# A change to a kernel

A Trainium2 kernel in raw Bass. Each change is traced through the code before it is run; then its result is given, and at the end why.

## The inputs

From the reference program:

~~~python
D_MODEL = 1024
BATCH = 1
SEQ = 256
DEPTH = 1
DEC_BATCH = 8
DEC_SEQ = 8
PAST_LEN = 1024
PAGE_SIZE = 128
HEAD_DIM = 64
N_FOX_HEADS = 8
N_MOBA_HEADS = 8
FOX_WIDTH = N_FOX_HEADS * HEAD_DIM
MOBA_WIDTH = N_MOBA_HEADS * HEAD_DIM
IN_WIDTH = 3 * FOX_WIDTH + N_FOX_HEADS + 3 * MOBA_WIDTH
FOX_QBLOCK = 128
MOBA_BLOCK = 256
MOBA_TOPK = 3
MOBA_QCHUNK = 16
T5_BUCKETS = 32
T5_MAX_DIST = 128
N_GROUPS = 4
EXPERTS_PER_GROUP = 8
N_EXPERTS = N_GROUPS * EXPERTS_PER_GROUP
TOPK_IN_GROUP = 2
D_EXPERT = D_MODEL // 4
MOE_ROW_BLOCK = 128
RMS_EPS = 1e-6
kernel_name = 'hymba_fox_moba_hmoe_decode_step'
~~~

The reference program's inputs, by name, type and shape:

~~~text
x_prompt: float32 [1, 256, 1024]
x_sample: float32 [8, 8, 1024]
cache_fox_k: float32 [1, 80, 128, 8, 64]
cache_fox_v: float32 [1, 80, 128, 8, 64]
cache_fox_logf: float32 [1, 80, 128, 8]
cache_moba_k: float32 [1, 80, 128, 8, 64]
cache_moba_v: float32 [1, 80, 128, 8, 64]
page_table: int32 [8, 8]
c_prompt: float32 [1, 1024]
c_sample: float32 [8, 1024]
w_ada: float32 [1, 1024, 6144]
b_ada: float32 [1, 6144]
g_attn: float32 [1, 1024]
w_in: float32 [1, 1024, 3080]
b_forget: float32 [1, 8]
g_out_fox: float32 [1, 512]
g_out_moba: float32 [1, 512]
t5_bias: float32 [32, 8]
w_out: float32 [1, 1024, 1024]
g_ffn: float32 [1, 1024]
w_router_group: float32 [1, 1024, 4]
b_router_group: float32 [1, 4]
w_router_expert: float32 [1, 1024, 32]
b_router_expert: float32 [1, 32]
w1: float32 [1, 32, 1024, 256]
w3: float32 [1, 32, 1024, 256]
w2: float32 [1, 32, 256, 1024]
g_final: float32 [1024]
~~~

## The kernel

This version passes the check below. Parts that the changes do not touch are left out, as marked.

~~~python
from contextlib import ExitStack
import numpy as np
import concourse.bass as bass
from concourse import mybir
F32 = mybir.dt.float32
I32 = mybir.dt.int32
U32 = mybir.dt.uint32
ALU = mybir.AluOpType
ACT = mybir.ActivationFunctionType
AX = mybir.AxisListType
P = 128
D = 1024
KC = D // P
NP = 256
NB = 8
NQ = 8
NS = NB * NQ
NT = NP + NS
TILES = [(0, P), (P, P), (2 * P, NS)]
# ... lines 20 to 29 left out
NE = NG * EPG
DE = 256
FC = DE // P
BLK = 64
ASSIGN = 2 * NT
SORTED = ASSIGN + BLK
MAXOV = (ASSIGN - 1) // BLK
BUCKETS = 32
# ... lines 38 to 49 left out
NLATE = P
# ... lines 51 to 54 left out
def make_constants():
    c = np.zeros((P, NCONST + NEARLY + NLATE), np.float32)
    k, m = np.arange(P)[:, None], np.arange(P)[None, :]
    def put(name, v):
        a, b = CONST[name]
        c[:, a:b] = v
    put("ident", k == m)
    put("ones", 1.0)
    put("suf_lo", (k // 32 == m // 32) & (k > m))
    put("suf_page", k // 32 > m // 32)
    head, group, query = 2 * (m // 32) + m // 8 % 2, m // 16 % 2, m % 8
    put("pick", np.where(k < 64, (group == 0) & (k % 8 == head), (group == 1) & (k % 64 == 8 * head + query)))
    put("pick_own", (k < 64) & (k % 8 == query))
    seq = np.arange(NB)[None, :]
    put("of_seq", (k >= 64) | (k // 8 == seq))
    put("of_seq_own", (k < 64) & (k // 8 == seq))
    put("moba_neg", np.where(k // 16 % 2 == 1, NEG, 0.0))
    put("causal", np.where(np.arange(2 * P)[None, :] <= P + k, 0.0, NEG))
    j, q = np.arange(P)[:, None], np.arange(NS)[None, :]
    put("own_mask", np.where((j // NQ == q // NQ) & (q <= j), 0.0, NEG))
    put("neg_prefix", np.where((j // NQ == q // NQ) & (j <= q), -1.0, 0.0))
    put("before", k < m)
    put("block_no", np.array([[1, 2, 3, 4]]))
    put("iota32", np.arange(NE)[None, :])
    put("iota_ov", np.arange(MAXOV)[None, :])
    put("lane", k % 32)
    put("row_no", k % BLK)
# ... lines 82 to 88 stand in the diff
    half = BUCKETS // 2
    large = half + (np.log(np.maximum(dist, 1).astype(np.float32) / half) / np.float32(np.log(P / half))
                    * half).astype(np.int32)
    bucket = np.where(dist < half, dist, np.minimum(large, BUCKETS - 1))
# ... lines 93 to 96 left out
def trunk_kernel(nc, ins, outs):
# ... lines 98 to 105 left out
    scr_h = nc.dram_tensor("scr_h", (NT, D), F32).ap()
    scr_g = nc.dram_tensor("scr_g", (NSEQ, D), F32).ap()
    scr_y = nc.dram_tensor("scr_y", (ASSIGN + MAXOV * BLK, D), F32).ap()
    y_halves = scr_y[0:ASSIGN, :].rearrange("r (h n) -> (r h) n", h=2)
    with ExitStack() as ctx:
# ... lines 111 to 114 left out
        RS = 3
        SLOT = 8 * D
# ... lines 117 to 119 left out
        slot = [ring[:, i * SLOT:(i + 1) * SLOT] for i in range(RS)]
        eplace = [3, 2, 1, 0]
        eslot = [ring[:, i * ESLOT:(i + 1) * ESLOT] for i in eplace]
        work = sb("work", [P, 19456])
# ... lines 124 to 138 left out
        def const(name, rows=P):
            a, b = CONST[name]
            return cst[0:rows, a:b] if a < NCONST else early[0:rows, a - NCONST:b - NCONST]
# ... lines 142 to 157 left out
        def region(a, n):
            return work[:, a:a + n]
# ... lines 160 to 197 left out
        y_st = region(14848, D).rearrange("p (a n) -> p a n", a=2)
# ... lines 199 to 202 left out
        y_a = region(0, 3 * D).rearrange("p (t d) -> p t d", t=3)
        y_b3 = [region(3072, D), region(4096, D), region(17408, D)]
        small = sb("small", [P, 640])
# ... lines 206 to 214 left out
        rt = sb("rt", [P, 254])
# ... lines 216 to 228 left out
        wt = rt[:, 174:180].rearrange("p (a t) -> p a t", a=2)
        ids = rt[:, 180:186].rearrange("p (a t) -> p a t", a=2)
        poss = rt[:, 192:198].rearrange("p (a t) -> p a t", a=2)
        ss_f = rt[:, 198:201]
        ei8 = sb("ei8", [P, 3, 8], U32)
        posu = sb("posu", [P, 6], U32)
        y_row = sb("y_row", [P, NE], U32)
        row_tok = sb("row_tok", [P, ASSIGN // P], U32)
        NJ = ASSIGN // P
# ... lines 238 to 241 left out
        back_no = region(17264, NLATE)
        whole = region(17248, 6)
        frac = region(17254, 6)
        sel_e = small[:, 108:204].rearrange("p (t n) -> p t n", t=3)
        A = region(16064, 192).rearrange("p (a t n) -> p a t n", a=2, t=3)
        Asum = small[:, 204:300].rearrange("p (t n) -> p t n", t=3)
        rank = small[:, 300:396].rearrange("p (t n) -> p t n", t=3)
        tmp6 = region(15872, 192).rearrange("p (i n) -> p i n", i=6)
        tmp3 = small[:, 396:492].rearrange("p (t n) -> p t n", t=3)
        place_m = small[:, 492:588].rearrange("p (t n) -> p t n", t=3)
        cnt = p_half[:, 0:32]
        start = p_half[:, 32:64]
        extra = p_half[:, 64:96]
        ovb = p_half[:, 96:128]
        rowf = p_half[:, 128:160]
        ov_off = p_half[:, 160:192]
# ... lines 258 to 265 stand in the diff
        mr_s = [rstd[:, NP:], region(18176, NS)]
        e_sig = region(17408, DE).rearrange("p (a n) -> p a n", a=2)
# ... lines 268 to 273 stand in the diff
        assert MAXOV == 9
        ps = [ctx.enter_context(nc.psum_tensor(f"ps{i}", [P, 512], F32)) for i in range(8)]
        ring_in = [sem(f"ring_in{i}") for i in range(RS)]
        k_in = [sem(f"k_in{g}") for g in range(2)]
# ... lines 278 to 281 left out
        out_mm = sem("out_mm")
        table_in, cst_in, c_in, par_in, x_in, small_in = [sem(n) for n in (
            "table_in", "cst_in", "c_in", "par_in", "x_in", "small_in")]
        head_in = sem("head_in")
        y_in = [sem(f"y_in{t}") for t in range(3)]
        names = """fin_x fin_scaled v_row pool_set page_in c_exp ada_half ada_row mod_tp head_tp head_ev x_tp
# ... lines 288 to 293 left out
            lg_ready sel_rdy rank_mm tabs slot idx_mm idx h_out htok_tp htok_ev g2_tp g2_ev sort_tp
            sorted_a sorted_v h_mm h_exp hid hid_tp hid_t y_ev_a y_ev_v y_dma0 y_dma1 ov_in ov_hx ov_h ov_exp
            ov_hid zero_dma fin_sq fin_sqrt fin_v fin_out r_a""".split()
        S = {n: sem(n) for n in names}
# ... lines 298 to 302 left out
        FIRST = HELD + 1
# ... lines 304 to 310 left out
        PROJ = ([(True, 2, j * P, j) for j in range(8)]
# ... lines 312 to 314 left out
        def proj_evac(r):
            transposed, _, _, d = PROJ[r]
# ... lines 317 to 339 left out
        OUT_ROUNDS = ([(m, 0, NP) for m in range(4)] + [(m, 0, NT) for m in range(4, KC)]
# ... lines 341 to 344 left out
        def _(sp):
            sp.dma_start(c_row[0:1, :], c_prompt).then_inc(c_in, 16)
            sp.dma_start(c_row[1:NSEQ, :], c_sample).then_inc(c_in, 16)
# ... lines 348 to 399 left out
            sp.wait_ge(S["sort_tp"], 2 * (ASSIGN // P))
# ... lines 401 to 407 left out
            def load_w2_dyn(e, k, inc):
                if W2_PARTS[k] == 1:
                    sp.dma_start(w2_of[k], expert_at(w2, e, "o (k p) n -> p (o k) n")).then_inc(inc, 16)
                else:
                    for f in range(FC):
                        sp.dma_start(w2_rows[k][f], w2[0, bass.ds(e, 1), f * P:(f + 1) * P, :]
# ... lines 414 to 417 left out
            with sp.Fori(0, (NE - HELD - 2) // HELD) as turn:
                for k in range(HELD):
# ... lines 420 to 423 left out
                    sp.wait_ge(out_mm, turn * HELD + k + 1)
                    load_w2_dyn(e - 2, k, w2_in[k])
            for e in (NE - 2, NE - 1):
                sp.wait_ge(out_mm, e - HELD + 1)
                load_w2(e, place(e)[0])
            sp.wait_ge(out_mm, 26 + 1)
            sp.wait_ge(c_in, 48)
            sp.dma_start(g_prompt, scr_g[0:1, :].partition_broadcast(P).rearrange("p o n -> p (o n)")
                         ).then_inc(par_in, 16)
            sp.dma_start(g_sample[0:NS, :], bass.AP(scr_g.tensor, D, [[D, NB], [0, NQ], [1, D]])
# ... lines 434 to 440 stand in the diff
                    e = sp.value_load(ov_i[0:1, bass.ds(i + MAXOV, 1)], min_val=0, max_val=NE - 1)
# ... lines 442 to 447 stand in the diff
        @block.gpsimd
        def _(pool):
            nc.gpsimd.memset(page_no[:], 0).then_inc(S["pool_set"], 1)
            zeros = work[0:BLK, 9216:9216 + D]
            nc.gpsimd.memset(zeros, 0.0).then_inc(S["pool_set"], 1)
# ... lines 453 to 459 left out
            pool.wait_ge(S["pool_set"], 1)
# ... lines 461 to 467 left out
            pool.indirect_dma_start(logf_pages, None, cache_fox_logf[0].rearrange("r t h -> r (t h)"),
                                    bass.IndirectOffsetOnAxis(page_no[:, 0:1], 0)).then_inc(S["logf_in"], 16)
# ... lines 470 to 478 left out
            pool.wait_ge(S["pool_set"], 2)
            pool.dma_start(scr_y[ASSIGN:, :].rearrange("(j p) d -> p j d", p=BLK),
                           zeros.unsqueeze(1).broadcast_to([BLK, MAXOV, D])).then_inc(S["zero_dma"], 16)
# ... lines 482 to 508 left out
            def load_values(p):
# ... lines 510 to 513 left out
                for g in range(2):
                    load_rows(cache_v[g], slot[1 + p % 2][:, 4096 * g:4096 * g + 4096], p, v_in[p % 2])
# ... lines 516 to 526 left out
            pool.dma_start(back_no, consts[:, NCONST + NEARLY:]).then_inc(small_in, 16)
            for t, (t0, n) in enumerate(TILES):
                pool.wait_ge(S["htok_ev"], 6 + 2 * t)
                pool.dma_start(scr_h[t0:t0 + n, :], h_tok[0:n, t, :]).then_inc(S["h_out"], 16)
            pool.wait_ge(S["idx"], 1)
            pool.wait_ge(S["h_out"], 16 * 3)
            for j in range(NJ):
                pool.indirect_dma_start(h_rows[:, j, :], None, scr_h, bass.IndirectOffsetOnAxis(row_tok[:, j:j + 1], 0)
                                        ).then_inc(rows_in[j][0], 16)
            pool.wait_ge(S["sorted_a"], ASSIGN // P)
            pool.wait_ge(S["sorted_v"], ASSIGN // P)
            pool.wait_ge(S["tabs"], 1)
            def block_columns(e, par, first=False):
                r = pool.value_load(start_i[0:1, bass.ds(e, 1)], min_val=0, max_val=ASSIGN)
                if not first:
                    pool.wait_ge(S["h_mm"], e - 1)
                nc.gpsimd.tensor_copy(h_cur[:, par], h_sort[:, :, bass.ds(r, BLK)]).then_inc(S["hx"], 1)
# ... lines 544 to 572 stand in the diff
            act.dma_start(x_tok[0:NS, 2, :], x_sample.rearrange("b i d -> (b i) d")).then_inc(x_in, 16)
            at = 0
            for v, n in ((b_ada, 48), (g_attn, 8), (g_ffn, 8), (g_out_fox, 4), (g_out_moba, 4)):
                act.dma_start(par_row[at:at + n, :], v[0].rearrange("(a p) -> a p", p=P)).then_inc(par_in, 16)
# ... lines 577 to 579 left out
            for k in range(0, KC, 2):
                act.wait_ge(S["x_tp"], k + 1)
                nc.scalar.copy(xT[:, k, :], ps[k % 4][:, 0:NT]).then_inc(S["x_ev_a"], 1)
# ... lines 583 to 587 left out
            def ada_evac(m):
# ... lines 589 to 591 left out
                nc.scalar.copy(ada_row[m % 2], ps[6 + m % 2][:, 0:256]).then_inc(S["ada_row"], 1)
# ... lines 593 to 597 left out
            def proj_round(r):
                act.wait_ge(S["proj_mm"], r + 1)
                if r == SAMPLE_VALUES[0]:
                    (d0, s0), (d1, s1) = sample_values(r)
                    nc.scalar.copy(d0, s0)
                    nc.scalar.copy(d1, s1).then_inc(S["proj_a"], 1)
# ... lines 604 to 664 left out
            def prompt_turned(n):
# ... lines 666 to 668 left out
                nc.scalar.copy(pr_pt[:, n % 2, :], ps[4 + n % 2][:, 0:384]).then_inc(S["pr_pt"], 1)
# ... lines 670 to 675 left out
            for p in range(9):
# ... lines 677 to 682 left out
                if p == 5:
                    set_queries(1)
                    nc.scalar.copy(k_own[:, 0:PC, :], qkT[:, PC:2 * PC, NP:])
                    nc.scalar.copy(k_own[:, PC:, :], qkT[:, 3 * PC:4 * PC, NP:]).then_inc(S["q_set"], 1)
            def pick(p):
                nc.scalar.activation(pick_b[p % 2], const("pick"), ACT.Copy, scale=const("of_seq")[:, p:p + 1])
                nc.scalar.activation(pick_own_b[p % 2], const("pick_own", NS), ACT.Copy,
                                     scale=const("of_seq_own", NS)[:, p:p + 1]).then_inc(S["pick_set"], 1)
            def turned_keys(p, j0, j1):
                for j in range(j0, j1, 2):
                    act.wait_ge(S["kt_tp"], 16 * p + j + 1)
                    dst, src = key_evac(p, j)
                    nc.scalar.copy(dst, src).then_inc(S["kt_a"], 1)
# ... lines 696 to 705 left out
            def pair_turned(p):
# ... lines 707 to 711 left out
                nc.scalar.copy(p_own, ps[4][0:NS, 0:P]).then_inc(S["p_ev"], 1)
# ... lines 713 to 748 left out
            for r, (k, t0, t1) in enumerate(OUT_ROUNDS):
                act.wait_ge(S["wo_done"], r + 1)
                nc.scalar.activation(sq[:, k, t0:t1], xT[:, k, t0:t1], ACT.Square).then_inc(S["sq2"], 1)
# ... lines 752 to 761 left out
            for r in range(12):
                act.wait_ge(S["htok_tp"], r + 1)
                dst, src = tok_evac(r)
                nc.scalar.copy(dst, src).then_inc(S["htok_ev"], 1)
# ... lines 766 to 770 left out
            for hf in range(2):
                nc.scalar.copy(g2_row[:, 512 * hf:512 * hf + 512], ps[hf][0:NSEQ, :]).then_inc(S["g2_ev"], 1)
            act.wait_ge(S["g2_ev"], 2)
            act.dma_start(scr_g, g2_row).then_inc(c_in, 16)
# ... lines 775 to 778 left out
            def block_exp(e, par, hidden_full, done):
                act.wait_ge(hidden_full, e + 1)
                nc.scalar.activation(e_sig[:, par, :], ps[par][:, 0:P], ACT.Exp, scale=-1.0).then_inc(done, 1)
            def block_turned(e, par):
                act.wait_ge(S["hid_tp"], e + 1)
                nc.scalar.copy(hid_t[:, par, :, :], ps[6][:, 0:P].rearrange("p (f t) -> p f t", f=FC)
                               ).then_inc(S["hid_t"], 1)
            def block_y_act(par, before, done):
                act.wait_ge(out_mm, done)
                if before is not None:
                    act.wait_ge(S[f"y_dma{par}"], before * 16)
                nc.scalar.copy(y_st[0:BLK, par, :], ps[2 + par][0:BLK, :]).then_inc(S["y_ev_a"], 1)
            def store_overflow(i):
                act.wait_ge(S["y_ev_a"], i + NE + 1)
                act.wait_ge(S["y_ev_v"], i + NE + 1)
                for hf in range(2):
                    act.dma_start(scr_y[bass.ds(i * BLK + ASSIGN, BLK), 512 * hf:512 * hf + 512],
                                  y_st[BLK * hf:BLK * hf + BLK, 0, :]).then_inc(S["y_dma0"], 16)
            block_exp(0, 0, S["h_mm"], S["h_exp"])
            def act_step(e):
                block_exp(e, e % 2, S["h_mm"], S["h_exp"])
                block_turned(e - 1, (e - 1) % 2)
                if e >= 2:
                    block_y_act(e % 2, e // 2 - 1 if e >= 4 else None, e - 1)
            for e in range(1, FIRST):
                act_step(e)
            with act.Fori(0, TURNS) as turn:
                for k in range(HELD):
                    e = turn * HELD + FIRST + k
                    par = (FIRST + k) % 2
                    block_exp(e, par, S["h_mm"], S["h_exp"])
                    block_turned(e - 1, 1 - par)
                    block_y_act(par, turn * (HELD // 2) + (FIRST + k) // 2 - 1, e - 1)
            for e in range(LAST, NE):
# ... lines 813 to 819 stand in the diff
                    block_exp(i, 0, S["ov_h"], S["ov_exp"])
                    block_turned(i + NE, 0)
                    act.wait_ge(S["y_dma0"], i * 32 + 16 * (NE // 2))
                    act.wait_ge(out_mm, i + NE + 1)
                    nc.scalar.copy(y_st[0:BLK, 0, :], ps[2][0:BLK, :]).then_inc(S["y_ev_a"], 1)
                    store_overflow(i)
            def final_scale(t):
                n = TILES[t][1]
                act.wait_ge(y_in[t], 32)
                nc.scalar.activation(y_a[0:n, t, :], y_a[0:n, t, :], ACT.Copy, scale=wt[0:n, 0, t:t + 1]
                                     ).then_inc(S["fin_scaled"], 1)
            def final_root(t):
                n = TILES[t][1]
                ss = ss_f[0:n, t:t + 1]
                act.wait_ge(S["fin_x"], t + 1)
                nc.scalar.activation(y_b3[t][0:n, :], x_tok2[0:n, t, :], ACT.Square, accum_out=ss
# ... lines 836 to 841 stand in the diff
                    final_root(t - 1)
            final_root(2)
            act.wait_ge(S["fin_v"], 2)
# ... lines 845 to 852 left out
        def _(v):
            chain = [0]
            def link(ins):
                chain[0] += 1
                ins.then_inc(S["vl"], 1)
                v.wait_ge(S["vl"], chain[0])
            tt, ts, stt = nc.vector.tensor_tensor, nc.vector.tensor_scalar, nc.vector.scalar_tensor_tensor
# ... lines 860 to 862 left out
            link(ts(c_sig, c_sig, 1.0, None, ALU.add))
# ... lines 864 to 866 left out
            bias_rows = work[0:H, 17408:17408 + WROW]
            nc.vector.memset(bias_rows, NEG).then_inc(S["t5_ev"], 1)
            for k in range(1, KC, 2):
                v.wait_ge(S["x_tp"], k + 1)
                nc.vector.tensor_copy(xT[:, k, :], ps[k % 4][:, 0:NT]).then_inc(S["x_ev_v"], 1)
# ... lines 872 to 874 left out
            def inv_rms(dst, src, n):
                ts(dst, src, 1.0 / n, EPS, ALU.mult, ALU.add).then_inc(S["var_done"], 1)
# ... lines 877 to 905 left out
            for k in range(KC):
                a, b = [modT[:, m * KC + k, 0:1] for m in (MOD_SCALE1, MOD_SHIFT1)]
                ts(hT[:, k, 0:NP], hT[:, k, 0:NP], a, b, ALU.mult, ALU.add).then_inc(S["h_done"], 1)
            v.wait_ge(cst_in, 16)
            v.wait_ge(table_in, 16)
            for a in range(4):
                rows = slice(32 * a, 32 * a + 32)
                ts(v_row[rows, :], tables[rows, :].rearrange("p (g a) -> p g a", a=4)[:, :, a], float(PAGE // 4),
                   const("lane")[rows, :], ALU.mult, ALU.add).then_inc(S["v_row"], 1)
            def proj_round(r):
# ... lines 916 to 922 left out
                ts(dst, src, scale, None, ALU.mult).then_inc(S["proj_v"], 1)
# ... lines 924 to 931 left out
            nc.vector.tensor_copy(lfT[:, NT // 2:], ps[4][32:32 + H, 0:NT // 2]).then_inc(S["fg_v"], 1)
            v.wait_ge(S["fg_v"], 1)
            link(ts(lfT[:], lfT[:], bfg[:, 0:1], None, ALU.add))
            stt(az, lfT[:], -1.0, lfT[:], ALU.mult, ALU.max).then_inc(S["fg_v"], 1)
# ... lines 936 to 940 left out
            ts(ez, ez, 1.0, None, ALU.add).then_inc(S["fg_v"], 1)
# ... lines 942 to 1018 left out
            def prompt_max(n):
# ... lines 1020 to 1030 left out
                ts(pr_m[:, n % 4, :], pr_m[:, n % 4, :], -1.0, None, ALU.mult).then_inc(S["pr_max"], 1)
            def prompt_norm(n):
# ... lines 1033 to 1035 left out
                ts(pr_p[n % 4][1], pr_p[n % 4][1], pr_l[:, n % 4, 1:2], None, ALU.mult).then_inc(S["pr_norm"], 1)
# ... lines 1037 to 1060 left out
            def pair_bias(p):
# ... lines 1062 to 1078 left out
                ts(bias5, pen5, top1, None, ALU.subtract).then_inc(S["bias_set"], 1)
# ... lines 1080 to 1085 left out
            def pair_scaled(p):
# ... lines 1087 to 1089 left out
                ts(o_nat, ps[3][:, 0:2 * P], inv1, None, ALU.mult).then_inc(S["o_set"], 1)
# ... lines 1091 to 1100 left out
            for p in range(NB):
# ... lines 1102 to 1116 left out
                if p < 2:
                    v.wait_ge(S["ossq"], p + 1)
                    ts(mr_p[p], ps[5][:, 0:NP], 1.0 / W, EPS, ALU.mult, ALU.add).then_inc(S["var_done"], 1)
                pair_scaled(p)
            pair_output(NB - 1)
            for g in range(2):
                v.wait_ge(S["ossq_s"], g + 1)
                ts(mr_s[g], ps[g][:, 0:NS], 1.0 / W, EPS, ALU.mult, ALU.add).then_inc(S["var_done"], 1)
# ... lines 1125 to 1133 left out
            def out_round(r):
                m, t0, t1 = OUT_ROUNDS[r]
# ... lines 1136 to 1155 left out
            ts(rstd[:, 0:NP], ps[0][:, 0:NP], 1.0 / D, EPS, ALU.mult, ALU.add).then_inc(S["var_done"], 1)
# ... lines 1157 to 1164 left out
            ts(rstd[:, NP:], ps[1][:, 0:NS], 1.0 / D, EPS, ALU.mult, ALU.add).then_inc(S["var_done"], 1)
# ... lines 1166 to 1188 left out
            tt(tex.unsqueeze(2), em8[:, :, 1:2], em8[:, :, 0:1], ALU.subtract).then_inc(S["lg_ready"], 1)
            link(nc.vector.tensor_copy(ids, ei8[:, :, 0:2].rearrange("p t a -> p a t")))
            link(tt(A.rearrange("p a t n -> p (a t) n"), const("iota32").unsqueeze(1).broadcast_to([P, 6, NE]),
                    ids.rearrange("p a t -> p (a t)").unsqueeze(2).broadcast_to([P, 6, NE]), ALU.is_equal))
            link(nc.vector.memset(A[NS:, :, 2, :], 0.0))
            tt(Asum, A[:, 0], A[:, 1], ALU.add).then_inc(S["sel_rdy"], 1)
# ... lines 1195 to 1197 left out
            link(tt(start, start, ps[2][:, 96:128], ALU.subtract))
            link(tt(place_m, rank_ps, start.unsqueeze(1).broadcast_to([P, 3, NE]), ALU.add))
            link(stt(tmp6.rearrange("p (a t) n -> p a t n", a=2), A, 1.0 / P,
                     place_m.unsqueeze(1).broadcast_to([P, 2, 3, NE]), ALU.mult, ALU.mult))
            link(nc.vector.tensor_reduce(frac, tmp6, AX.X, ALU.add))
            link(tt(past, frac.unsqueeze(2).broadcast_to([P, 6, NJ + 1]),
                    const("iota32")[:, 0:NJ + 1].unsqueeze(1).broadcast_to([P, 6, NJ + 1]), ALU.is_ge))
            link(nc.vector.tensor_reduce(whole, past, AX.X, ALU.add))
            link(tt(in_tile, past[:, :, 0:NJ], past[:, :, 1:NJ + 1], ALU.subtract))
            link(tt(frac, frac, whole, ALU.subtract))
            v.wait_ge(small_in, 16 * 7)
            tt(tok_in.rearrange("p (a t) j -> p a t j", a=2), in_tile.rearrange("p (a t) j -> p a t j", a=2),
               const("tok_no").unsqueeze(1).unsqueeze(3).broadcast_to([P, 2, 3, NJ]), ALU.mult)
            tt(at_col, back_no.unsqueeze(1).broadcast_to([P, 6, P]),
               frac.unsqueeze(2).broadcast_to([P, 6, P]), ALU.is_equal).then_inc(S["slot"], 1)
            link(nc.vector.tensor_copy(rank, rank_ps))
            link(nc.vector.tensor_copy(cnt, ps[2][:, 96:128]))
            v.wait_ge(S["idx_mm"], 1)
            nc.vector.tensor_copy(row_tok[:], ps[3][:, 0:NJ]).then_inc(S["idx"], 1)
            link(ts(extra, cnt, float(BLK), None, ALU.is_gt))
            for m in range(2, NT // BLK):
                link(stt(extra, cnt, float(BLK * m), extra, ALU.is_gt, ALU.add))
            link(nc.vector.tensor_tensor_scan(ovb, ones32, extra, 0.0, ALU.mult, ALU.add))
# ... lines 1221 to 1231 stand in the diff
            link(tt(tmp3, tmp3, ov_off.unsqueeze(1).broadcast_to([P, 3, NE]), ALU.mult))
            link(tt(place_m, tmp3, rank, ALU.add))
            link(tt(place_m, place_m, start.unsqueeze(1).broadcast_to([P, 3, NE]), ALU.add))
# ... lines 1235 to 1241 stand in the diff
            link(tt(wt[:, 1, :], wt[:, 1, :], gsum, ALU.mult))
            link(nc.vector.reciprocal(wt[:, 0, :], wt[:, 1, :]))
            link(tt(wt[:, 1, :], wt[:, 0, :], tex, ALU.mult))
            for j in range(NJ):
                v.wait_ge(S["sort_tp"], 2 * j + 2)
                nc.vector.tensor_copy(h_sort[:, 4:8, j * P:(j + 1) * P],
# ... lines 1248 to 1266 stand in the diff
                steps = [lambda: ts(s, s, 1.0, None, ALU.add), lambda: nc.vector.reciprocal(s, s),
                         lambda: tt(s, s, a, ALU.mult), lambda: tt(hid[:, par, :], s, b, ALU.mult)]
                for i, st in enumerate(steps):
                    if i:
                        v.wait_ge(hid_sig, e * 4 + i)
                    st().then_inc(hid_sig, 1)
            def block_y(par, before, done):
                v.wait_ge(out_mm, done)
                if before is not None:
                    v.wait_ge(S[f"y_dma{par}"], before * 16)
                nc.vector.tensor_copy(y_st[BLK:, par, :], ps[2 + par][BLK:, :]).then_inc(S["y_ev_v"], 1)
            def dve_step(e):
                hidden(e, e % 2, S["h_exp"], S["hid"])
                if e >= 2:
# ... lines 1281 to 1286 stand in the diff
                    hidden(e, (FIRST + k) % 2, S["h_exp"], S["hid"])
                    block_y((FIRST + k) % 2, turn * (HELD // 2) + (FIRST + k) // 2 - 1, e - 1)
# ... lines 1289 to 1295 stand in the diff
                    v.wait_ge(S["ov_h"], i + 1)
                    hidden(i, 0, S["ov_exp"], S["ov_hid"])
                    v.wait_ge(out_mm, i + NE + 1)
                    v.wait_ge(S["y_dma0"], i * 32 + 16 * (NE // 2))
                    nc.vector.tensor_copy(y_st[BLK:, 0, :], ps[2][BLK:, :]).then_inc(S["y_ev_v"], 1)
            v.wait_ge(par_in, 16 * 8)
            def final_sum(t):
                n = TILES[t][1]
                a, b, x = y_a[0:n, t, :], y_b3[t][0:n, :], x_tok2[0:n, t, :]
                v.wait_ge(S["fin_scaled"], t + 1)
                link(stt(a, b, wt[0:n, 1, t:t + 1], a, ALU.mult, ALU.add))
                link(tt(a, a, g_of[t][0:n, :], ALU.mult))
                tt(x, x, a, ALU.add).then_inc(S["fin_x"], 1)
            def final_norm(t):
                n = TILES[t][1]
# ... lines 1311 to 1314 left out
                stt(x, x, ss_f[0:n, t:t + 1], gfin[0:n, :], ALU.mult, ALU.mult).then_inc(S["fin_v"], 1)
# ... lines 1316 to 1321 left out
        def _(pe):
            mm, tp = nc.tensor.matmul, nc.tensor.transpose
            pe.wait_ge(cst_in, 16)
            pe.wait_ge(c_in, 32)
# ... lines 1326 to 1374 left out
            tp(ps[5][:, 0:72], par_row, const("ident", 72)[:, 0:72]).then_inc(S["head_tp"], 1)
# ... lines 1376 to 1382 left out
            def forget_gate():
# ... lines 1384 to 1389 left out
                mm(ps[7][0:H, 0:REV + FWD], t5[:], dist_oh, start=True, stop=True).then_inc(S["t5_mm"], 1)
            def key_rows(r):
                g, t = r // 3, r % 3
                t0, n = TILES[t]
# ... lines 1394 to 1440 left out
            def proj_round(r):
# ... lines 1442 to 1448 left out
                for k in range(KC):
# ... lines 1450 to 1459 left out
                    else:
                        t0, n = TILES[d[1]]
# ... lines 1462 to 1618 left out
            mm(ps[2][:, 64:68], pick_b[0], tab_sum, start=True, stop=True).then_inc(S["cb_mm"], 1)
# ... lines 1620 to 1638 left out
            def out_round(r):
                m, t0, t1 = OUT_ROUNDS[r]
# ... lines 1641 to 1669 left out
            def tok_turn(r):
                which, t, hf = TOK_ROUNDS[r]
                src = (xT, hT)[which]
                t0, n = TILES[t]
                if r >= 4:
                    pe.wait_ge(S["htok_ev"], r - 3)
                for c in range(4):
                    last = tp(ps[4 + r % 4][0:n, c * P:(c + 1) * P], src[:, 4 * hf + c, t0:t0 + n], ident)
# ... lines 1678 to 1681 left out
            for k in range(KC):
                pe.wait_ge(S["h2_prompt"], k + 1)
                for t, (t0, n) in enumerate(TILES[0:2]):
                    mm(ps[1 + t][0:n, 0:36], hT[:, k, t0:t0 + n], wr[:, k, :], start=(k == 0), stop=(k == KC - 1))
            pe.wait_ge(S["h2_normed"], KC + 1)
            for k in range(KC):
                last = mm(ps[3][0:NS, 0:36], hT[:, k, NP:], wr[:, k, :], start=(k == 0), stop=(k == KC - 1))
# ... lines 1689 to 1692 left out
            mm(ps[2][:, 0:96], const("before"), Asum, start=True, stop=False)
            mm(ps[2][:, 32:96], ones, Asum[:, 0:2, :], start=False, stop=False)
            mm(ps[2][:, 64:96], ones, Asum[:, 0, :], start=False, stop=True)
            for t in range(3):
                last = mm(ps[2][:, 96:128], ones, Asum[:, t, :], start=(t == 0), stop=(t == 2))
# ... lines 1698 to 1700 left out
                last = tp(ps[k // 4][0:NSEQ, k % 4 * P:(k % 4 + 1) * P], gate2[:, k, :], ident)
            last.then_inc(S["g2_tp"], 1)
            pe.wait_ge(S["g2_ev"], 2)
            pe.wait_ge(S["slot"], 1)
# ... lines 1705 to 1710 stand in the diff
                    pe.wait_ge(S["sorted_a"], j - 1)
                    pe.wait_ge(S["sorted_v"], j - 1)
                for hf in range(2):
                    for k in range(4):
# ... lines 1715 to 1717 left out
            def block_hidden(k, par, done):
                w = w13_of[k]
                for c in range(KC):
                    for f in range(FC):
                        o = ps[par][BLK * f:BLK * f + BLK, 0:DE].rearrange("t (a n) -> t a n", a=2)
                        last = mm(o, h_cur[:, par, c, :], w[:, c, f], start=(c == 0), stop=(c == KC - 1))
                last.then_inc(done, 1)
            def block_turn(par):
                tp(ps[6][:, 0:P], hid[:, par, :], ident).then_inc(S["hid_tp"], 1)
            def block_out(k, par, freed):
                for f in range(FC):
                    for hf in range(2):
                        last = mm(ps[2 + par][BLK * hf:BLK * hf + BLK, :], hid_t[:, par, f, :],
                                  w2_rows[k][f][:, 512 * hf:512 * hf + 512], start=(f == 0), stop=(f == FC - 1))
                last.then_inc(freed, 1)
            def step_hidden(e, par, k, used):
# ... lines 1734 to 1737 left out
                block_hidden(k, par, S["h_mm"])
            def step_out(e, par, k, used):
                pe.wait_ge(S["hid_t"], e + 1)
                pe.wait_ge(w2_in[k], used * 16 * W2_PARTS[k])
                if not (isinstance(e, int) and e < 2):
                    pe.wait_ge(S["y_ev_a"], e - 1)
                    pe.wait_ge(S["y_ev_v"], e - 1)
                block_out(k, par, out_mm)
            def step_turn(e, par):
                pe.wait_ge(S["hid"], e * 4 + 4)
                if not (isinstance(e, int) and e < 1):
                    pe.wait_ge(S["hid_t"], e)
                block_turn(par)
            def pe_step(e):
                step_hidden(e, e % 2, *place(e))
                step_turn(e - 1, (e - 1) % 2)
# ... lines 1754 to 1758 left out
            with pe.Fori(0, TURNS) as turn:
                for k in range(HELD):
                    e = turn * HELD + FIRST + k
                    par = (FIRST + k) % 2
                    step_hidden(e, par, *place_in_turn(turn, k))
                    step_turn(e - 1, 1 - par)
# ... lines 1765 to 1772 stand in the diff
            nov = pe.value_load(nov_i[0:1, 0:1], min_val=0, max_val=MAXOV)
            with pe.If(nov > 0):
                with pe.Fori(0, nov) as i:
                    pe.wait_ge(S["ov_in"], i * 48 + 48)
# ... lines 1777 to 1781 left out
                    pe.wait_ge(S["y_ev_a"], i + NE)
                    pe.wait_ge(S["y_ev_v"], i + NE)
                    block_out(0, 0, out_mm)
# ... lines 1785 to 1792 left out
def kernel(**inputs):
# ... lines 1794 to 1800 left out
    outs = [nc.dram_tensor(f"out_{i}", s, F32, kind="ExternalOutput").ap() for i, s in enumerate(_OUTS)]
# ... lines 1802 to 1804 left out
~~~

## The check

Each version is built for the chip and then run in the instruction-level simulator with its race detector on. The run must end, and the outputs must be finite and agree with the reference within bounds. A version can fail by a data race, a semaphore race, a deadlock, NaN or inf, wrong values, a read of memory that it has not written, or a refusal by the build. The simulator fills memory that was never written with NaN and refuses most reads of bytes that still belong to an earlier tile.

## Change 1, to the kernel above

~~~diff
--- before.py
+++ after.py
@@ -82,7 +82,7 @@
     tok = P * np.arange(3)[None, :] + k
     put("tok_no", np.where(tok < NT, tok, 0))
     put("back_no", (m - P) / P)
-    put("row_half", 2 * (k % BLK) + k // BLK)
+    put("row_half", k // BLK)
     return c
 def make_distance_onehot():
     dist = np.concatenate([REV - 1 - np.arange(REV), np.arange(FWD)])
@@ -258,8 +258,12 @@
         ones32 = p_half[:, 192:224]
         ov_hi = rt[0:1, 202:234]
         ov_tab = rt[0:1, 234:252].rearrange("p (a n) -> p a n", a=2)
-        ov_a = work[0:1, 14848:14848 + MAXOV * NE].rearrange("p (j n) -> p j n", j=MAXOV)
-        ov_b = work[0:1, 14848 + MAXOV * NE:14848 + 2 * MAXOV * NE].rearrange("p (j n) -> p j n", j=MAXOV)
+        ov_a = small[0:1, 0:MAXOV * NE].rearrange("p (j n) -> p j n", j=MAXOV)
+        ov_b = small[0:1, MAXOV * NE:2 * MAXOV * NE].rearrange("p (j n) -> p j n", j=MAXOV)
+        ranks = rt[:, 42:48]
+        at_rank = region(16384, 6 * BLK).rearrange("p (i m) -> p i m", i=6)
+        row_val = region(16768, 192).rearrange("p (a t n) -> p a t n", a=2, t=3)
+        y_last = region(15872, 512)
         sq_early = [region(17408, NP), region(17408 + NP, NP), small[:, 0:NP], small[:, NP:2 * NP]]
         root_load = small[:, 639:640]
         mr_p = [rstd[:, 0:NP], region(17920, NP)]
@@ -268,6 +272,7 @@
         hid = region(17408 + DE, DE).rearrange("p (a n) -> p a n", a=2)
         hid_t = region(17920, 2 * FC * BLK).rearrange("p (a f t) -> p a f t", a=2, f=FC)
         eps_col = rt[:, 253:254]
+        ov_mark, ov_mark2 = rt[:, 252:253], rt[:, 48:49]
         start_i = sb("start_i", [1, NE], I32)
         ov_i = sb("ov_i", [1, 2 * MAXOV], I32)
         nov_i = sb("nov_i", [1, 1], I32)
@@ -434,7 +439,7 @@
                          ).then_inc(par_in, 16)
             sp.dma_start(gfin, g_final.rearrange("(o d) -> o d", o=1).partition_broadcast(P)
                          .rearrange("p o n -> p (o n)")).then_inc(par_in, 16)
-            sp.wait_ge(S["tabs"], 2)
+            sp.wait_ge(S["tabs"], 3)
             nov = sp.value_load(nov_i[0:1, 0:1], min_val=0, max_val=MAXOV)
             with sp.If(nov > 0):
                 with sp.Fori(0, nov) as i:
@@ -442,6 +447,12 @@
                     sp.wait_ge(out_mm, i + NE)
                     load_w13_dyn(e, 0, S["ov_in"])
                     load_w2_dyn(e, 0, S["ov_in"])
+            sp.wait_ge(S["pool_set"], 3)
+            for par in range(2):
+                sp.wait_ge(S[f"y_dma{par}"], 16 * NE // 2)
+            for t, (t0, n) in enumerate(TILES):
+                sp.dma_start(y_a[0:n, t, :], scr_y[t0:t0 + n, :]).then_inc(y_in[t], 16)
+                sp.dma_start(y_b3[t][0:n, :], scr_y[NT + t0:NT + t0 + n, :]).then_inc(y_in[t], 16)
             sp.wait_ge(S["out_fox"], 16 * 8)
             sp.wait_ge(S["out_moba"], 16 * 6)
             sp.wait_ge(S["fin_out"], 16 * 3)
@@ -544,29 +555,39 @@
             def store_block(e):
                 pool.wait_ge(S["y_ev_a"], e + 1)
                 pool.wait_ge(S["y_ev_v"], e + 1)
-                pool.indirect_dma_start(y_halves, bass.IndirectOffsetOnAxis(y_row[:, e:e + 1], 0), y_st[:, e % 2, :],
+                pool.indirect_dma_start(y_halves, bass.IndirectOffsetOnAxis(y_row[:, e:e + 1], 0),
+                                        y_last if e == NE - 1 else y_st[:, e % 2, :],
                                         None, bounds_check=2 * ASSIGN - 1, oob_is_err=False
                                         ).then_inc(S[f"y_dma{e % 2}"], 16)
             for e in range(NE):
                 block_columns(e, e % 2, e < 2)
+                if e == 4:
+                    pool.wait_ge(S["tabs"], 2)
                 if e >= 4:
                     store_block(e - 4)
             for e in range(NE - 4, NE):
                 store_block(e)
-            for par in range(2):
-                pool.wait_ge(S[f"y_dma{par}"], 16 * NE // 2)
-            pool.wait_ge(S["tabs"], 2)
+            pool.wait_ge(S["tabs"], 3)
             nov = pool.value_load(nov_i[0:1, 0:1], min_val=0, max_val=MAXOV)
             with pool.If(nov > 0):
+                for par in range(2):
+                    pool.wait_ge(S[f"y_dma{par}"], 16 * NE // 2)
                 with pool.Fori(0, nov) as i:
                     r = pool.value_load(ov_i[0:1, bass.ds(i, 1)], min_val=0, max_val=ASSIGN)
                     nc.gpsimd.tensor_copy(h_cur[:, 0], h_sort[:, :, bass.ds(r, BLK)]).then_inc(S["ov_hx"], 1)
                     pool.wait_ge(S["y_dma0"], i * 32 + 16 * (NE // 2) + 32)
-            for t, (_, n) in enumerate(TILES):
-                for a, y in enumerate((y_a[0:n, t, :], y_b3[t][0:n, :])):
-                    pool.indirect_dma_start(y, None, scr_y,
-                                            bass.IndirectOffsetOnAxis(posu[0:n, 3 * a + t:3 * a + t + 1], 0)
-                                            ).then_inc(y_in[t], 16)
+                nc.gpsimd.memset(rt[:, 49:50], 0.0).then_inc(S["pool_set"], 1)
+                for t, (_, n) in enumerate(TILES):
+                    pool.wait_ge(y_in[t], 32)
+                    for a, y in enumerate((y_a[0:n, t, :], y_b3[t][0:n, :])):
+                        pool.indirect_dma_start(y, None, scr_y,
+                                                bass.IndirectOffsetOnAxis(posu[0:n, 3 * a + t:3 * a + t + 1], 0),
+                                                bounds_check=ASSIGN + MAXOV * BLK - 1, oob_is_err=False
+                                                ).then_inc(y_in[t], 16)
+                for t in range(3):
+                    pool.wait_ge(y_in[t], 64)
+            nc.gpsimd.memset(ov_mark, 0.0).then_inc(S["pool_set"], 1)
+            nc.gpsimd.memset(ov_mark2, 0.0).then_inc(S["slot"], 1)
         @block.scalar
         def _(act):
             act.dma_start(x_tok[:, 0:2, :], x_prompt[0].rearrange("(t p) d -> p t d", p=P)).then_inc(x_in, 16)
@@ -813,7 +834,8 @@
                 act_step(e)
             block_turned(NE - 1, 1)
             block_y_act(0, NE // 2 - 1, NE - 1)
-            block_y_act(1, NE // 2 - 1, NE)
+            act.wait_ge(out_mm, NE)
+            nc.scalar.copy(y_last[0:BLK, :], ps[3][0:BLK, :]).then_inc(S["y_ev_a"], 1)
             nov = act.value_load(nov_i[0:1, 0:1], min_val=0, max_val=MAXOV)
             with act.If(nov > 0):
                 with act.Fori(0, nov) as i:
@@ -836,6 +858,7 @@
                                      ).then_inc(S["fin_sq"], 1)
                 act.wait_ge(S["fin_sq"], t + 1)
                 nc.scalar.activation(ss, ss, ACT.Sqrt, scale=1.0 / D, bias=eps_col[0:n, :]).then_inc(S["fin_sqrt"], 1)
+            act.wait_ge(S["slot"], 3)
             for t in range(3):
                 final_scale(t)
                 if t:
@@ -1221,11 +1244,16 @@
             link(nc.vector.tensor_copy(ov_hi, ovb[0:1, :]))
             link(tt(ovb, ovb, extra, ALU.subtract))
             link(nc.vector.tensor_copy(start_i[:], start[0:1, :]))
-            link(ts(rowf, cnt, const("row_no"), float(2 * ASSIGN), ALU.is_le, ALU.mult))
-            link(stt(rowf, start, 2.0, rowf, ALU.mult, ALU.add))
-            link(ts(rowf, rowf, const("row_half"), None, ALU.add))
-            link(nc.vector.tensor_copy(y_row[:], rowf))
             nc.vector.memset(h_sort[:, :, ASSIGN:], 0.0).then_inc(S["tabs"], 1)
+            link(tt(tmp6.rearrange("p (a t) n -> p a t n", a=2), A, rank.unsqueeze(1).broadcast_to([P, 2, 3, NE]),
+                    ALU.mult))
+            link(nc.vector.tensor_reduce(ranks, tmp6, AX.X, ALU.add))
+            link(ts(ranks, ranks, 1.0 / P, -1.0, ALU.mult, ALU.add))
+            for a in range(2):
+                stt(row_val[:, a], const("tok_no").unsqueeze(2).broadcast_to([P, 3, NE]), float(a * NT), A[:, a],
+                    ALU.add, ALU.mult)
+            tt(at_rank, back_no[:, 0:BLK].unsqueeze(1).broadcast_to([P, 6, BLK]),
+               ranks.unsqueeze(2).broadcast_to([P, 6, BLK]), ALU.is_equal).then_inc(S["slot"], 1)
             link(ts(ov_off, ovb, float(BLK), float(ASSIGN - BLK), ALU.mult, ALU.add))
             link(tt(ov_off, ov_off, start, ALU.subtract))
             link(ts(tmp3, rank, float(BLK), None, ALU.is_ge))
@@ -1235,7 +1263,8 @@
             for a in range(2):
                 link(tt(tmp3, A[:, a], place_m, ALU.mult))
                 link(nc.vector.tensor_reduce(poss[:, a, :], tmp3, AX.X, ALU.add))
-            link(nc.vector.tensor_copy(posu[:].rearrange("p (a t) -> p a t", a=2), poss))
+            link(ts(ranks, poss.rearrange("p a t -> p (a t)"), float(ASSIGN), 4096.0, ALU.is_lt, ALU.mult))
+            link(tt(posu[:], poss.rearrange("p a t -> p (a t)"), ranks, ALU.add))
             v.wait_ge(S["r_a"], 2)
             link(nc.vector.reduce_sum(gsum, gex, AX.X))
             link(ts(wt[:, 1, :], tex, 1.0, None, ALU.add))
@@ -1248,19 +1277,26 @@
                                       ps[2 * (j % 2) + 1][:, :].rearrange("p (k n) -> p k n", k=4)
                                       ).then_inc(S["sorted_v"], 1)
             v.wait_ge(c_in, 48)
+            v.wait_ge(S["idx_mm"], 2)
+            link(ts(rowf, cnt, const("row_no"), float(2 * ASSIGN), ALU.is_le, ALU.mult))
+            link(stt(rowf, ps[7][:, 0:32], 2.0, rowf, ALU.mult, ALU.add))
+            ts(y_row[:], rowf, const("row_half"), None, ALU.add).then_inc(S["tabs"], 1)
             jb = const("iota_ov", 1).unsqueeze(2).broadcast_to([1, MAXOV, NE])
-            link(tt(ov_a, ovb[0:1, :].unsqueeze(1).broadcast_to([1, MAXOV, NE]), jb, ALU.is_le))
-            link(tt(ov_b, ov_hi.unsqueeze(1).broadcast_to([1, MAXOV, NE]), jb, ALU.is_gt))
-            link(tt(ov_a, ov_a, ov_b, ALU.mult))
-            link(tt(ov_b, ov_a, const("iota32", 1).unsqueeze(1).broadcast_to([1, MAXOV, NE]), ALU.mult))
-            link(nc.vector.tensor_reduce(ov_tab[:, 1, :], ov_b, AX.X, ALU.add))
-            link(tt(ov_b, jb, ovb[0:1, :].unsqueeze(1).broadcast_to([1, MAXOV, NE]), ALU.subtract))
-            link(ts(ov_b, ov_b, float(BLK), float(BLK), ALU.mult, ALU.add))
-            link(tt(ov_b, ov_b, start[0:1, :].unsqueeze(1).broadcast_to([1, MAXOV, NE]), ALU.add))
-            link(tt(ov_b, ov_b, ov_a, ALU.mult))
-            link(nc.vector.tensor_reduce(ov_tab[:, 0, :], ov_b, AX.X, ALU.add))
-            link(nc.vector.tensor_copy(ov_i[:], ov_tab.rearrange("p a n -> p (a n)")))
-            nc.vector.tensor_copy(nov_i[:], ov_hi[:, NE - 1:NE]).then_inc(S["tabs"], 1)
+            def overflow_tables(part):
+                if part == 0:
+                    link(tt(ov_a, ovb[0:1, :].unsqueeze(1).broadcast_to([1, MAXOV, NE]), jb, ALU.is_le))
+                    link(tt(ov_b, ov_hi.unsqueeze(1).broadcast_to([1, MAXOV, NE]), jb, ALU.is_gt))
+                    link(tt(ov_a, ov_a, ov_b, ALU.mult))
+                    link(tt(ov_b, ov_a, const("iota32", 1).unsqueeze(1).broadcast_to([1, MAXOV, NE]), ALU.mult))
+                    link(nc.vector.tensor_reduce(ov_tab[:, 1, :], ov_b, AX.X, ALU.add))
+                else:
+                    link(tt(ov_b, jb, ovb[0:1, :].unsqueeze(1).broadcast_to([1, MAXOV, NE]), ALU.subtract))
+                    link(ts(ov_b, ov_b, float(BLK), float(BLK), ALU.mult, ALU.add))
+                    link(tt(ov_b, ov_b, start[0:1, :].unsqueeze(1).broadcast_to([1, MAXOV, NE]), ALU.add))
+                    link(tt(ov_b, ov_b, ov_a, ALU.mult))
+                    link(nc.vector.tensor_reduce(ov_tab[:, 0, :], ov_b, AX.X, ALU.add))
+                    link(nc.vector.tensor_copy(ov_i[:], ov_tab.rearrange("p a n -> p (a n)")))
+                    nc.vector.tensor_copy(nov_i[:], ov_hi[:, NE - 1:NE]).then_inc(S["tabs"], 1)
             def hidden(e, par, exp_sig, hid_sig):
                 v.wait_ge(exp_sig, e + 1)
                 a, b, s = ps[par][:, 0:P], ps[par][:, P:2 * P], e_sig[:, par, :]
@@ -1281,6 +1317,8 @@
                     block_y(e % 2, e // 2 - 1 if e >= 4 else None, e - 1)
             for e in range(FIRST):
                 dve_step(e)
+                if e < 2:
+                    overflow_tables(e)
             with v.Fori(0, TURNS) as turn:
                 for k in range(HELD):
                     e = turn * HELD + FIRST + k
@@ -1289,7 +1327,8 @@
             for e in range(LAST, NE):
                 dve_step(e)
             block_y(0, NE // 2 - 1, NE - 1)
-            block_y(1, NE // 2 - 1, NE)
+            v.wait_ge(out_mm, NE)
+            nc.vector.tensor_copy(y_last[BLK:, :], ps[3][BLK:, :]).then_inc(S["y_ev_v"], 1)
             nov = v.value_load(nov_i[0:1, 0:1], min_val=0, max_val=MAXOV)
             with v.If(nov > 0):
                 with v.Fori(0, nov) as i:
@@ -1705,6 +1744,12 @@
             for i in range(6):
                 last = mm(ps[3][:, 0:NJ], at_col[:, i, :], tok_in[:, i, :], start=(i == 0), stop=(i == 5))
             last.then_inc(S["idx_mm"], 1)
+            pe.wait_ge(S["slot"], 2)
+            for half in range(2):
+                for i in range(6):
+                    last = mm(ps[7][BLK * half:BLK * half + BLK, 0:32], at_rank[:, i, :],
+                              row_val[:, i // 3, i % 3, :], start=(i == 0), stop=(i == 5))
+            last.then_inc(S["idx_mm"], 1)
             for j in range(ASSIGN // P):
                 pe.wait_ge(rows_in[j][0], rows_in[j][1] + 16)
                 if j >= 2:
@@ -1765,8 +1810,8 @@
                     step_out(e - 2, par, *place_in_turn(turn, k, 2))
             for e in range(LAST, NE):
                 pe_step(e)
+            step_turn(NE - 1, 1)
             step_out(NE - 2, 0, *place(NE - 2))
-            step_turn(NE - 1, 1)
             step_out(NE - 1, 1, *place(NE - 1))
             pe.wait_ge(S["y_ev_a"], NE)
             pe.wait_ge(S["y_ev_v"], NE)
~~~

### Trace

1. Hunks in order.
- `row_half` becomes `k // BLK`.
- `ov_a`, `ov_b` move from work 14848 to `small` 0:576. New views: `ranks` (rt 42:48), `at_rank` (work 16384:16768), `row_val` (16768:16960), `y_last` (15872:16384).
- `ov_mark`, `ov_mark2` are rt 252 and 48.
- SP waits `tabs` 3, then `pool_set` 3 and both `y_dma`, and loads `y_a`, `y_b3` plainly.
- Pool: block 31 is stored from `y_last`; waits on `tabs` 2 and 3; gathers only under overflow; marker memsets.
- ACT and DVE: block 31 goes to `y_last`; ACT waits `slot` 3.
- DVE: rank tables, `y_row` from ps[7], `posu` offset, overflow tables split.
- PE: 12 matmuls into ps[7]; last turn moved ahead.

2. Does the new row number mean the same bytes that the plain load reads? `ranks` becomes rank/128 - 1, and `back_no` is (m-128)/128. Both are exact in fp32, so `at_rank` is 1 where rank equals m, 0..63. `row_val` is (token + a*320)*A. The product sums to the assignment number of expert n at rank m. For rows 64..127 of t=2, `memset(A[NS:, :, 2, :], 0.0)` makes `row_val` zero, so their rank-0 match adds nothing. For m >= cnt, `is_le` adds 1280 and the row number passes `bounds_check=2 * ASSIGN - 1`, 1279. Otherwise the row is 2*(token + 320a) + half. In `y_halves` that is half `half` of scr_y row token + 320a, what `scr_y[t0:t0 + n]` and `scr_y[NT + t0:...]` read. The values agree.

3. Operands of the ps[7] matmul: K=128, M=64, N=32, outputs at partitions 0 and 64. The two halves lie in different quadrants, so each group's `start=True` clears only its own bits, by the PSUM page of the Trainium skill. The DVE `stt` has one PSUM input, ps[7], and `rowf` in SBUF. The u32 outputs of `ts` and `tt` convert small exact integers.

4. Who else holds ps[7]? `tok_turn` uses ps[4 + r % 4], last at r=11. PE reaches the new matmuls after `pe.wait_ge(S["g2_ev"], 2)`, and ACT copies the g2 halves after all 12 token evacuations; its queue is strict FIFO. Sorting uses ps[0..3], blocks ps[0..3] and ps[6]. Nothing printed touches ps[7] while DVE reads it, and DVE waits `idx_mm` 2.

5. Does the PE/DVE handshake cycle? PE: `idx_mm` 1, wait `slot` 2, `idx_mm` 2, then sort transposes. DVE: wait `idx_mm` 1, `idx`, `tabs` 1, then `slot` 2, all before its first `sort_tp` wait. It asks for `idx_mm` 2 only after the five sort rounds. No cycle. `row_val` is completed by the increment on the later `at_rank` instruction of the same FIFO engine.

6. Does `at_rank` write over live bytes? DVE passes `idx_mm` 1 first, so PE has finished with `at_col`, wherever that is. The places of `h_rows`, `at_col` and what is held in rt 42:50 are in left-out lines. `tmp6` is reused after `rank` is linked; A stays intact until `poss`. `ranks` is overwritten for `posu` only after `at_rank` was issued and many linked instructions later.

7. `ov_a`/`ov_b` over `small` 0:576 cover Asum, rank, tmp3, place_m. Asum's PE readers end before `idx_mm`; the other readers are earlier linked DVE instructions. `overflow_tables(0)` runs after `hidden(0)`, part 1 after `hidden(1)`. They read `ovb`, `ov_hi`, `start`, which no printed line overwrites. `nov_i` raises `tabs` to 3. ACT and PE load it after later `hid` steps of DVE.

8. `y_row` readiness: `store_block(0)` comes at pool e=4, behind `pool.wait_ge(S["tabs"], 2)`. `block_columns` needs only `start_i`, linked before `tabs` 1. DVE gives `tabs` 2 before `hidden(0)`, so nothing circles.

9. Last blocks. Even stores reach y_dma0 = 16*16 = 256, odd ones y_dma1 = 256. Block 31 writes `y_last`, not y_st[:,1], so dropping its `y_dma1` wait leaves no overwrite. `y_last` covers tmp6 and A, whose final use is `poss`, long before. Both evacuations wait `out_mm` 32.

10. PE order: `step_turn(31)` needs `hid` 128 and `hid_t` 31. DVE's `hidden(31)` precedes its wait on `out_mm` 30, given by `step_out(29)`. ACT's `block_turned(30)` gives `hid_t` 31. ACT then waits `out_mm` 30 in `block_y_act` before writing hid_t[:,1] for 31, so the reads of block 29 are over. `step_out(30)` reads parity 0. No cycle.

11. Final loads without overflow: pool's `ov_mark` memset gives `pool_set` 3; SP also waits both `y_dma` at 256, the full count, so all stores have landed. y_b3[2] covers `e_sig`, `hid`, `hid_t`; block 31's store implies their readers finished. Each y_in reaches 32. ACT waits `slot` 3, whose third increment follows pool's `tabs` 3 and hence both DVE ones. Could pool's increment meet PE's `slot` 2? No: `tabs` 3 follows `idx_mm` 2.

12. With overflow, the code asks this order: pool finishes the loop, its memset gives `pool_set` 3, SP loads, pool waits y_in 32, gathers, waits 64, then gives `slot` 3. Positions below 640 become +4096 and fall past bound 1215, so they keep SP's rows; overflow positions replace theirs. No deadlock: SP's weight loop ends before its own `pool_set` wait.

13. Does SP read unwritten scr_y? Every assignment of rank < 64 has been stored. An assignment of rank >= 64 has no row below 640, so if an expert takes more than 64 the plain load copies unwritten DRAM into `y_a` or `y_b3`, later replaced by the gather. Mean load is 640/32 = 20, so overflow needs three times that; the router inputs are not printed. The values would still end finite, but the read itself would be of unwritten memory.

14. Weighing: mapping, counters and bank use close. The riskiest new access is SP's read of `scr_y` rows, closed by both `y_dma` waits at 256 when no expert exceeds 64. The open residue is the overflow read, a G if the data overflow, and left-out placements in rt and work. The forecast is a pass.

Verdict before the run: it passes the check (chance of passing: 77 in 100).

### Result

The version passed the check. It also gave the right result on a Trainium2 chip.

## Why change 1 passed

A near version failed with a data race:

~~~text
RaceCondition: Single-core race (core 0)
WRITE(work) without proper synchronization with prior op READ(work) that updates c_in to 48, but this WRITE only waited on c_in >= 32. The prior op is SDMA packets on HWDGE queue of Activation (qActDynamicHW) engines 0,1,2,3,4,5,6,7,8 (#23 on engine 0).
Prior Instruction I-1836 : ACT DMACopy wait:S[g2_ev]>=2 out=[dt.float32@scr_g_set:[[1024, 9], [1, 1024]]] in=[dt.float32@work_set+14848:[[19456, 9], [1, 1024]]] queue=qActDynamicHW mode=Copy oob_is_err=True cce_op=AluOpType.bypass single_packet=False ant_dge_precooked=True  update:S[c_in]+=16
[cut]
~~~

From that version to this one (the hunks that bear on the fault; 6 others are left out):

~~~diff
--- before.py
+++ after.py
@@ -1275,7 +1277,8 @@
                                       ps[2 * (j % 2) + 1][:, :].rearrange("p (k n) -> p k n", k=4)
                                       ).then_inc(S["sorted_v"], 1)
+            v.wait_ge(c_in, 48)
             v.wait_ge(S["idx_mm"], 2)
             link(ts(rowf, cnt, const("row_no"), float(2 * ASSIGN), ALU.is_le, ALU.mult))
-            link(stt(rowf, ps[3][:, 32:64], 2.0, rowf, ALU.mult, ALU.add))
+            link(stt(rowf, ps[7][:, 0:32], 2.0, rowf, ALU.mult, ALU.add))
             ts(y_row[:], rowf, const("row_half"), None, ALU.add).then_inc(S["tabs"], 1)
             jb = const("iota_ov", 1).unsqueeze(2).broadcast_to([1, MAXOV, NE])
~~~

The easiest place to break is a wait that looks spare. `act.dma_start(scr_g, g2_row).then_inc(c_in, 16)` reads work columns 14848 to 15871 on rows 0 to 8, and `y_st = region(14848, D)` reuses those columns. `ov_a` used to start at 14848, and DVE's `v.wait_ge(c_in, 48)` stood before its first write. Change 1 moves `ov_a` to `small` but keeps the wait.

The wait still guards ACT. `block_y_act` writes `y_st[0:BLK, par, :]`, which includes rows 0 to 8, and waits only `out_mm` and `y_dma`. Its order after the read runs through DVE: `c_in` 48, then `hidden(0)`, `hid`, PE's turn, `hid_t`, `step_out`, `out_mm`.

The near version lacks that line. Its message names I-1836, a read at `work_set+14848` that brings `c_in` to 48, and a write that had seen only 32. The cut message does not name the writer. ACT's copy of block 0 into `y_st` is likely, since DVE's `block_y` writes only rows 64 and up of `y_st`. The other changed line of the hunk only moves a PSUM read and does not touch `c_in`; the six other hunks are not printed.

The deciding rule comes from the message and code: in this kernel issuing the DMA does not order the later write, and its full `c_in` count must reach the writer, directly or through a chain. The DMA page agrees.

The trace in hindsight. The forecast was right, but no step examined `c_in`, so "counters and bank use close" in step 14 left the real risk unopened. It named SP's `scr_y` read as riskiest; the two `y_dma` waits at 256 do close that case.

Step 8 is false in "`block_columns` needs only": from e = 2 it also waits `h_mm` e - 1. Its conclusion stands, because the pool's `tabs` 2 wait comes after `block_columns(4)` and DVE raises `tabs` 2 before `hidden(0)`.

Step 7's list omits `sel_e` (108:204), the two `sq_early` views (0:512) and any left-out names; of `place_m`, only 492:576 is covered. Step 6 rested on left-out placements; the pass settles them for the simulator. Step 13's overflow read stays open only for other inputs: in this run the pass shows that no expert exceeded 64, since SP's plain load would then have read unwritten memory.

To carry over. When a buffer moves off memory that a DMA was reading, check whether the wait that stood before it also orders another engine's later write to the old bytes, through the semaphores in between, before calling that wait spare.
